# A change to a kernel

A Trainium2 kernel in raw Bass. Each change is traced through the code before it is run; then its result is given, and at the end why.

## The inputs

From the reference program:

~~~python
D_MODEL = 1024
BATCH = 1
SEQ = 512
DEPTH = 1
CHUNK = 64
Q_BLOCK = 128
MEM_LEN = 256
SB_HEADS = 8
SB_HEAD_DIM = 64
SB_W = SB_HEADS * SB_HEAD_DIM
RET_HEADS = 8
RET_QK_DIM = 64
RET_V_DIM = 128
RET_QK_W = RET_HEADS * RET_QK_DIM
RET_V_W = RET_HEADS * RET_V_DIM
ROPE_BASE = 10000.0
IN_SPLITS = (SB_W, SB_W, SB_W, RET_QK_W, RET_QK_W, RET_V_W, RET_V_W, D_MODEL, D_MODEL)
IN_W = sum(IN_SPLITS)
X_HEADS = 4
X_HEAD_DIM = D_MODEL // X_HEADS
N_EXPERTS = 32
TOP_K = 4
D_FF = D_MODEL
SWIGLU_LIMIT = 7.0
SWIGLU_ALPHA = 1.702
EXPERT_BLOCK = 128
NORM_EPS = 1e-5
kernel_name = "hybrid_stickbreak_retention_xattn_moe"
_drawn_inputs = setup_inputs
def setup_inputs(seed: int = 0) -> dict:
    key = jax.random.key(seed)
    ks = jax.random.split(key, 20)
    f32 = jnp.float32
    def w(k, shape, fan_in):
        return jax.random.normal(k, shape, f32) * fan_in ** -0.5
    def gain(k, shape):
        return 1.0 + 0.02 * jax.random.normal(k, shape, f32)
    L = DEPTH
    return {
        "x": jax.random.normal(ks[0], (BATCH, SEQ, D_MODEL), f32),
        "mem": jax.random.normal(ks[1], (BATCH, MEM_LEN, D_MODEL), f32),
        "g_mix": gain(ks[2], (L, D_MODEL)),
        "w_in": w(ks[3], (L, D_MODEL, IN_W), D_MODEL),
        "w_sb_o": w(ks[4], (L, SB_W, D_MODEL), SB_W),
        "w_ret_o": w(ks[5], (L, RET_V_W, D_MODEL), RET_V_W),
        "w_mix_out": w(ks[6], (L, D_MODEL, D_MODEL), D_MODEL),
        "g_xattn": gain(ks[7], (L, D_MODEL)),
        "g_mem": gain(ks[8], (L, D_MODEL)),
        "w_cq": w(ks[9], (L, D_MODEL, D_MODEL), D_MODEL),
        "w_ckv": w(ks[10], (L, D_MODEL, 2 * D_MODEL), D_MODEL),
        "w_co": w(ks[11], (L, D_MODEL, D_MODEL), D_MODEL),
        "g_moe": gain(ks[12], (L, D_MODEL)),
        "w_router": w(ks[13], (L, D_MODEL, N_EXPERTS), D_MODEL),
        "b_router": 0.01 * jax.random.normal(ks[14], (L, N_EXPERTS), f32),
        "w_exp_in": w(ks[15], (L, N_EXPERTS, D_MODEL, 2 * D_FF), D_MODEL),
        "b_exp_in": 0.01 * jax.random.normal(ks[16], (L, N_EXPERTS, 2 * D_FF), f32),
        "w_exp_out": w(ks[17], (L, N_EXPERTS, D_FF, D_MODEL), D_FF),
        "b_exp_out": 0.01 * jax.random.normal(ks[18], (L, N_EXPERTS, D_MODEL), f32),
        "g_final": gain(ks[19], (D_MODEL,)),
    }
def setup_inputs(seed=0):
    import zlib
    import numpy as np
    out = dict(_drawn_inputs(seed))
    spreads = {}
    factors = {'g_xattn': 3.022,
     'g_mem': 4.384,
     'b_exp_in': 37.054,
     'b_exp_out': 42.805,
     'g_final': 8.027,
     'g_moe': 5.034,
     'b_router': 7.202}
    for name, (base, spread) in spreads.items():
        noise = np.random.default_rng([zlib.crc32(name.encode()), seed]).standard_normal(out[name].shape)
        drawn = base * np.exp(spread * noise) if base else spread * noise
        out[name] = __import__('jax').numpy.asarray(drawn.astype(out[name].dtype))
    for name, factor in factors.items():
        out[name] = (out[name] * factor).astype(out[name].dtype)
    return out
~~~

## The kernel

This version passes the check below. Parts that the changes do not touch are left out, as marked.

~~~python
import itertools
from contextlib import ExitStack
import numpy as np
import concourse.bass as bass
from concourse import mybir
ALU = mybir.AluOpType
ACT = mybir.ActivationFunctionType
F32 = mybir.dt.float32
F32R = mybir.dt.float32r
BF16 = mybir.dt.bfloat16
U32 = mybir.dt.uint32
AX = mybir.AxisListType
P = 128
T = 512
TT = T // P
D = 1024
KT = D // P
# ... lines 18 to 22 left out
NE = 32
TOPK = 4
# ... lines 25 to 29 left out
GR = 3
# ... lines 31 to 43 left out
RAW = 4
CH = 2048
PC = CH // 2
SPL = 6
# ... lines 48 to 52 left out
EC = W1 + W2
# ... lines 54 to 58 left out
PAIRS = HEADS // 2
UNITS = [(p, kb) for p in range(PAIRS) for kb in (3, 2, 1, 0)]
# ... lines 61 to 136 left out
def layer_kernel(nc, x, mem, g_mix, w_in, w_sb_o, w_ret_o, w_mix_out, g_xattn, g_mem, w_cq, w_ckv, w_co,
                 g_moe, w_router, b_router, w_exp_in, b_exp_in, w_exp_out, b_exp_out, g_final,
                 c_mats, c_rot, c_dec, c_tok, out):
    slabs, DENSE, outs_total = lay_slabs()
    assert DENSE % RAW == 0
    DP = 2 * DENSE
    h_rows = nc.dram_tensor("h_rows", [T, D], F32, kind="Internal").ap()
    y_main = nc.dram_tensor("y_main", [LAST_ROW, D], F32, kind="Internal").ap()
    y_big, y_small = y_main[0:(BIG - 1) * CAP, :], y_main[(BIG - 1) * CAP:LAST_ROW, :]
    y_over = nc.dram_tensor("y_over", [(NC - NE) * CAP, D], F32, kind="Internal").ap()
    with ExitStack() as ctx:
        def sb(name, shape, dt=F32):
            return ctx.enter_context(nc.sbuf_tensor(name, shape, dt))
        def sem(name):
            return ctx.enter_context(nc.semaphore(name))
        dense = ExitStack()
        def early(name, shape, dt=F32):
# ... lines 154 to 159 stand in the diff
        raw = early("raw", [P, RAW, CH])
        wh = early("wh", [P, SPL, PC], F32R)
        wl = early("wl", [P, SPL, PC], F32R)
        oph = early("oph", [P, KT * T], F32R)
        opl = early("opl", [P, KT * T], F32R)
        acts = early("acts", [P, 3072], F32R)
        bias = early("bias", [P, BC], F32R)
# ... lines 167 to 174 stand in the diff
        ss, rstd = small[:, 24:28], small[:, 28:32]
        msum, mrstd = small[:, 32:34], small[:, 34:36]
        retstat = small[:, 36:60]
# ... lines 178 to 183 left out
        def w_(a, n):
            return work[:, a:a + n]
        def view(a, tiles, n):
            return w_(a, tiles * n).rearrange("p (t n) -> p t n", t=tiles)
        neg_from, neg_ones, rot_swap = (w_(14976 + P * n, P) for n in range(3))
        x_nat = view(0, TT, D)
        q_sb, k_sb, v_sb = view(0, 4, T), view(2048, 4, T), view(4096, TT, 512)
        soft = w_(6144, RING * 1024).rearrange("p (r h n) -> p r h n", r=RING, h=2)
        wts = w_(9216, RING * 1024).rearrange("p (r h n) -> p r h n", r=RING, h=2)
        q_r, k_r, v_r = view(12800, 4, T), view(2560, 4, T), view(4608, TT, D)
        y_r = view(8704, TT, D)
        cosine, sine = w_(0, T), w_(T, T)
        rot_tmp = view(1024, 2, T)
        decay = view(14848, 2, 2 * P)
        scores = view(0, 2, 1280)
        m_sb, m_ret = view(0, KT, T), view(4096, KT, T)
        res = view(8192, TT, D)
        xs2 = view(0, TT, D)
        q_x, k_x, v_x = view(0, KT, T), view(4096, KT, M), view(6144, MT, D)
        mem_nat = view(12288, MT, D)
        prob = view(12288, 4, M)
        prob_t = view(13312, 2, MT * T)
# ... lines 206 to 212 left out
        h_nat = view(0, TT, D)
        h_t = view(4096, 4, T)
        g_moe_b = w_(7168, D)
        mats2 = view(12288, 4, P)
        before, ones, iota, exp_rows = (mats2[:, n, :] for n in range(4))
        fill = {3: mats2[:, 0, 0:CAP], 2: mats2[:, 1, 0:LOW]}
        logit = view(12800, TT, NE)
        before_b, ones_b = (w_(15104 + 64 * n, 64).bitcast(BF16) for n in range(2))
# ... lines 221 to 227 stand in the diff
        for name, n in (("top", 32), ("topi", 32), ("idxf", 16), ("gate", 16), ("gsum", 4), ("grec", 4), ("nmax", 4),
                        ("rk", 16), ("jj", 16), ("rowf", 16), ("rowi", 16), ("oh", 512), ("sel", 128),
                        ("rank", 128), ("slot", 128), ("cnt", 32), ("slots", TT * NC), ("brt", 32), ("tabi", 32),
                        ("nov", 1), ("tokf", 2 * TT),
                        ("jm", 16), ("gate2", 16), ("rowj", 16), ("key", 32), ("ord", 32), ("base", 32), ("shift", 32),
                        ("apart", 16), ("glast", 4), ("rlast", 4), ("glate", 4), ("rlate", 4), ("tmpl", 16)):
# ... lines 234 to 240 stand in the diff
        gate = names["gate"].rearrange("p (t n) -> p t n", t=TT)
        rowi, rowj = names["rowi"].bitcast(U32), names["rowj"].bitcast(U32)
        oh = names["oh"].rearrange("p (t k e) -> p t k e", t=TT, k=TOPK)
        oh2 = moe[:, 1792:2304].rearrange("p (t k e) -> p t k e", t=TT, k=TOPK)
        sel = names["sel"].rearrange("p (t e) -> p t e", t=TT)
        rank = names["rank"].rearrange("p (t e) -> p t e", t=TT)
        slot = names["slot"].rearrange("p (t e) -> p t e", t=TT)
# ... lines 248 to 251 left out
        larger = moe[:, 1792:1792 + NE * NE].rearrange("p (e f) -> p e f", e=NE)
        holder = moe[0:1, 2816:2816 + NE * NE].rearrange("p (e f) -> p e f", e=NE)
        place = moe[:, 3840:3840 + NE]
        place_n = moe[:, 3872:3872 + NE]
        order_f = moe[0:1, 3904:3904 + NE]
        OB = (BLK - 1) * NE
        ov_ex, ov_pos, ov_c = (names["oh"][0:1, OB * n:OB * n + OB] for n in range(3))
        ov_tab = names["oh"][0:1, 3 * OB:3 * OB + OVER]
        def m_(a, n):
            return moe[:, a:a + n]
        xrows = moe[0:CAP, 0:D]
        def x_t(g):
            return m_(1024, KT * 32 * g).rearrange("p (k n) -> p k n", k=KT)
        def act_t(g):
            return m_(3328, g * 256).rearrange("p (h j s n) -> p h j s n", h=2, j=g, s=4)
        glu_s = m_(1792, GR * 256).rearrange("p (j a n) -> p j a n", j=GR, a=2)
        act_n = m_(2560, GR * 256).rearrange("p (j a n) -> p j a n", j=GR, a=2)
        y_sb = m_(4096, GR * 256).rearrange("p (j n) -> p j n", j=GR)
        pick = m_(4864, TT * CAP // 2).bitcast(BF16).rearrange("p (t n) -> p t n", t=TT)
        pick_f = m_(4096, TT * CAP).rearrange("p (t n) -> p t n", t=TT)
        tok_b = m_(5056, TT).bitcast(BF16).rearrange("p (t c) -> p t c", t=TT)
# ... lines 273 to 291 stand in the diff
        op_l = opl[:, :].rearrange("p (t n) -> p t n", t=KT)
        op2_h = op2[:, 0:2048].rearrange("p (t n) -> p t n", t=4)
        op2_l = op2[:, 2048:4096].rearrange("p (t n) -> p t n", t=4)
        opm_h = op2[:, 0:2048].rearrange("p (t n) -> p t n", t=KT)
# ... lines 296 to 298 left out
        w_landed = [sem(f"w_landed{n}") for n in range(RAW)]
        w_ring = [sem(f"w_ring{n}") for n in range(FIRST)] + w_landed[0:SLOTS - FIRST]
        w_hi, w_lo, w_used = sem("w_hi"), sem("w_lo"), sem("w_used")
# ... lines 302 to 311 left out
        z_done, soft_raw, soft_done, zc_done, wexp_done, wts_done, o_done, o_hi, o_lo = (
            sem(n) for n in ("z_done", "soft_raw", "soft_done", "zc_done", "wexp_done", "wts_done", "o_done", "o_hi", "o_lo"))
# ... lines 314 to 317 left out
        n_sq, n_inv, n_sqrt, n_xs = (sem(n) for n in ("n_sq", "n_inv", "n_sqrt", "n_xs"))
# ... lines 319 to 324 left out
        nat_ready, h_stored, b_one, b_hi, b_lo = (sem(n) for n in ("nat_ready", "h_stored", "b_one", "b_hi", "b_lo"))
# ... lines 326 to 339 left out
        def dense_source(g):
# ... lines 341 to 343 left out
            half, name = g - s.chunk0, s.name
            order = list(slabs)
            if order.index(name) < 13:
                src, col = w_in[0], order.index(name)
            else:
                src = {"so": w_sb_o, "ro": w_ret_o, "mo": w_mix_out, "mk": w_ckv, "mv": w_ckv,
# ... lines 350 to 355 stand in the diff
            if c < W1:
                return w_exp_in[0, bass.ds(e, 1), c * P:(c + 1) * P, :].rearrange("o p n -> p (o n)")
            q = c - W1
            return w_exp_out[0, bass.ds(e, 1), 2 * P * q:2 * P * q + 2 * P, :].rearrange("o (p a) n -> p (o a n)", a=2)
        UP0 = DP + W1
        UPS, DOWNS = DP + W1 - W2, DP + W1 + EC
        LAST = DP + NE * EC
# ... lines 363 to 370 left out
        def pair_out_act(act, p):
            act.wait_ge(o_done, 4 * p + 4)
            nc.scalar.activation(op2_h[:, p, :], ps[:, 6, :], ACT.Copy).then_inc(o_hi, 1)
        def cross_hi(act, hd):
            for dt in range(2):
                act.wait_ge(xo_done, 2 * hd + dt + 1)
                nc.scalar.activation(op_h[:, 2 * hd + dt, :], ps[:, 6 + dt, :], ACT.Copy).then_inc(op_hi, 1)
        def pair_out_dve(dve, p):
            dve.wait_ge(o_hi, p + 1)
            nc.vector.tensor_tensor(op2_l[:, p, :], ps[:, 6, :], op2_h[:, p, :], ALU.subtract).then_inc(o_lo, 1)
        def cross_lo(dve, hd):
            for dt in range(2):
                k = 2 * hd + dt
                dve.wait_ge(op_hi, 5 * KT + k + 1)
                nc.vector.tensor_tensor(op_l[:, k, :], ps[:, 6 + dt, :], op_h[:, k, :], ALU.subtract).then_inc(op_lo, 1)
# ... lines 386 to 397 left out
        def _(sp):
            for t in range(TT):
                sp.dma_start(x_nat[:, t, :], x[0, t * P:(t + 1) * P, :]).then_inc(in_x[t], 16)
            for g in range(DENSE):
                if g >= RAW:
                    sp.wait_ge(w_lo, 2 * (g - RAW + 1))
                sp.dma_start(raw[:, g % RAW, :].rearrange("p (a n) -> p a n", a=4),
                             dense_source(g)).then_inc(w_landed[g % RAW], 16)
            def load(e, c, s):
                sp.dma_start(held(s), expert_chunk(e, c)).then_inc(w_ring[s], 16)
# ... lines 408 to 420 stand in the diff
                elif s == FIRST + 2:
                    sp.wait_ge(h_stored, 16 * TT)
                    sp.wait_ge(xt_made, 1)
# ... lines 424 to 427 left out
            def expert_at(n):
                return sp.value_load(order[0:1, bass.ds(n, 1)], min_val=0, max_val=NE - 1)
            def refill(e, c, k, turn=0):
                sp.wait_ge(w_used, turn + (DP + k - SLOTS + 1))
# ... lines 432 to 434 left out
            sp.wait_ge(order_ready, 1)
            with sp.Fori(0, (NE - 2) // TURN) as m:
                some = [expert_at(m * TURN + (1 + i)) for i in range(TURN + 1)]
                for i in range(TURN):
                    for c in range(W1):
                        refill(some[i + 1], c, up_chunk(2 + i, c), m * (TURN * EC))
                    for q in range(W2):
                        refill(some[i], W1 + q, down_chunk(1 + i, q), m * (TURN * EC))
# ... lines 443 to 445 left out
            sp.wait_ge(w_used, DP + CHUNKS - SLOTS)
            load(final, EC - 1, (CHUNKS - 1) % SLOTS)
            sp.wait_ge(route_done, 2)
            n = sp.value_load(n_over, min_val=0, max_val=OVER)
            for tt in range(TT):
                sp.wait_ge(f_last, tt + 1)
                sp.dma_start(out[0, tt * P:(tt + 1) * P, :], o_sb[:, tt, :]).then_inc(stored[tt % 2], 16)
            with sp.If(n > 0):
                sp.wait_ge(row_used, (TT - 1) * TOPK)
                with sp.Fori(0, OVER) as j:
                    with sp.If(j < n):
                        b = sp.value_load(table[0:1, bass.ds(j, 1)], min_val=0, max_val=OB - 1)
                        sp.wait_ge(w_used, j * EC + (DP + NE * EC))
                        for c in range(EC):
                            load(b % NE, c, c)
                sp.wait_ge(stored[0], 32)
                sp.wait_ge(stored[1], 32)
                for tt in range(TT):
                    sp.wait_ge(f_last, TT + tt + 1)
                    sp.dma_start(out[0, tt * P:(tt + 1) * P, :], o_sb[:, tt, :]).then_inc(stored[tt % 2], 16)
                sp.wait_ge(stored[0], 64)
                sp.wait_ge(stored[1], 64)
            sp.wait_ge(stored[0], 32)
            sp.wait_ge(stored[1], 32)
        @block.gpsimd
        def _(pool):
# ... lines 472 to 475 left out
            pool.dma_start(w_(14976, 3 * P).rearrange("p (c n) -> p c n", c=3),
# ... lines 477 to 480 left out
            for step in range(len(UNITS) + 2):
                if step < len(UNITS):
# ... lines 483 to 487 left out
            pool.wait_ge(o_done, len(UNITS))
# ... lines 489 to 498 left out
            pool.dma_start(res, x[0].rearrange("(t p) d -> p t d", p=P)).then_inc(in_res, 16)
# ... lines 500 to 502 left out
            pool.dma_start(w_rt, w_router[0].rearrange("(k p) e -> p k e", p=P)).then_inc(in_rt, 16)
# ... lines 504 to 507 left out
            for r in range(3):
                rows = slice(32 * r, 32 * r + 32)
                pool.dma_start(bias_f[rows, 0:2 * D], b_exp_in[0]).then_inc(in_bias, 16)
                pool.dma_start(bias_f[rows, 2 * D:3 * D], b_exp_out[0]).then_inc(in_bias, 16)
            pool.wait_ge(in_bias, 96)
            nc.gpsimd.tensor_scalar(bias_f[0:96, D:2 * D], bias_f[0:96, D:2 * D], 1.0, None, ALU.add).then_inc(b_one, 1)
            pool.wait_ge(in_rt, 32)
            nc.gpsimd.tensor_tensor(w_rt, w_rt, g_moe_c.unsqueeze(2).to_broadcast([P, KT, NE]), ALU.mult).then_inc(rt_ready, 1)
# ... lines 516 to 559 left out
            pool.wait_ge(w_used, DP + up_chunk(NE - 1, W1))
            pool.wait_ge(gl_made, 1)
            pool.wait_ge(y_stored, (NE - 2) * 64)
            def early_row(u):
                pool.indirect_dma_start(out=y_rows[u], out_offset=None, in_=y_main,
# ... lines 565 to 576 left out
            with pool.If(n > 0):
                pool.wait_ge(at_made, NE)
                pool.wait_ge(n_sq, 18 + TT)
                nc.gpsimd.memset(xrows, 0.0).then_inc(zero_ready, 1)
                pool.wait_ge(zero_stored, 16)
                with pool.Fori(0, OVER) as j:
                    with pool.If(j < n):
# ... lines 584 to 589 left out
                        gather_rows(GR)
# ... lines 591 to 594 left out
                for u in range(TT * TOPK):
                    if u >= ROWS:
                        pool.wait_ge(over_used, u - ROWS + 1)
                    pool.indirect_dma_start(out=y_rows[u % ROWS], out_offset=None, in_=y_over,
                                            in_offset=bass.IndirectOffsetOnAxis(ap=rowj[:, u:u + 1], axis=0)
                                            ).then_inc(row_in[u % ROWS], 16)
                pool.wait_ge(over_used, TT * TOPK)
        @block.scalar
# ... lines 603 to 615 stand in the diff
                    if 2 * s.chunk0 + c + AHEAD < DP:
                        split(2 * s.chunk0 + c + AHEAD)
                    if c in meanwhile:
# ... lines 619 to 621 left out
                for t in range(s.tiles):
                    if t < s.tiles - 1:
                        act.wait_ge(tile_done, s.tile0 + t + 1)
                    else:
                        act.wait_ge(w_used, 2 * (s.chunk0 + s.chunks))
                    f(t).then_inc(tile_out["act"], 1)
            def norm_stats(xv, tiles, acc, rs, sq0, inv_n, junk=ps[:, 6:8, :].rearrange("p a n -> p (a n)")):
                for t in range(tiles):
                    if t:
                        act.wait_ge(n_sq, sq0 + t)
                    nc.scalar.activation(junk, xv[:, t, :], ACT.Square,
                                         accum_out=acc[:, t:t + 1]).then_inc(n_sq, 1)
                act.wait_ge(n_inv, inv_n)
                nc.scalar.activation(rs, rs, ACT.Sqrt).then_inc(n_sqrt, 1)
            def operand_hi(dst, n0, tiles, cols, gain=None, first_tr=0, first=0):
                for k in range(first, tiles):
                    act.wait_ge(tr_done, first_tr + k + 1)
                    src = ps[:, 4 + k % 4, 0:cols]
                    nc.scalar.activation(dst[:, k, :], src, ACT.Copy,
                                         scale=1.0 if gain is None else gain[:, k:k + 1]).then_inc(op_hi, 1)
            act.preload_act_table_set("sqrt_and_others")
            for t in range(TT):
                act.wait_ge(in_x[t], 16)
                if t:
                    act.wait_ge(n_sq, t)
                nc.scalar.activation(ps[:, 0:2, :].rearrange("p a n -> p (a n)"), x_nat[:, t, :], ACT.Square,
                                     accum_out=ss[:, t:t + 1]).then_inc(n_sq, 1)
# ... lines 649 to 658 left out
            def copy(dst, scale=1.0):
                def f(t):
                    return nc.scalar.activation(dst[:, t, :], ps[:, t, 0:dst.shape[2]], ACT.Copy, scale=scale)
# ... lines 662 to 664 left out
            def fill_out(name, dst, t, nth):
# ... lines 666 to 668 left out
                else:
                    act.wait_ge(w_used, 2 * (sl.chunk0 + sl.chunks))
                nc.scalar.activation(dst[:, t, :], ps[:, 7, :], ACT.Copy).then_inc(tile_out["act"], 1)
            act.preload_act_table_set("natural_log_exp_and_others")
            for step in range(len(UNITS) + 3):
                if step < len(UNITS):
                    p, kb = UNITS[step]
# ... lines 676 to 687 left out
                if 2 <= step < len(UNITS) + 2:
                    u = step - 2
                    n_u = T - P * UNITS[u][1]
                    act.wait_ge(zc_done, u + 1)
# ... lines 692 to 713 left out
            for h in range(HEADS):
# ... lines 715 to 718 left out
                for t in range(TT):
                    act.wait_ge(ro_out, 4 * h + t + 1)
                    yv = y_r[:, t, h * P:(h + 1) * P]
                    nc.scalar.activation(yv, yv, ACT.Copy, scale=rs[:, t:t + 1]).then_inc(y_done, 1)
# ... lines 723 to 735 left out
            norm_stats(mem_nat, MT, msum, mrstd, 4, 5, w_(14336, D))
# ... lines 737 to 740 left out
            act.wait_ge(w_used, 2 * slabs["ro1"].chunk0 + 4)
            for k in range(KT):
                act.wait_ge(tile_out["dve"], (slabs["ro0"].out0 if k < 4 else slabs["ro1"].out0 - 4) + k + 1)
                nc.scalar.activation(op_h[:, k, :], m_sb[:, k, :], ACT.Copy).then_inc(op_hi, 1)
# ... lines 745 to 747 left out
            norm_stats(res, TT, ss, rstd, 6, 6)
            for n in range(2):
                def into(t, n=n):
                    return nc.scalar.activation(k_x[:, 4 * n + t, :], ps[:, t, 0:M], ACT.Copy)
                take(f"mk{n}", into)
            for n in range(2):
                def into(t, n=n):
                    return nc.scalar.activation(v_x[:, t, n * 512:(n + 1) * 512], ps[:, t, :], ACT.Copy)
                take(f"mv{n}", into)
            operand_hi(op_h, 32, KT, T, gxat_c, 3 * KT)
            for n in range(2):
                def into(t, n=n):
                    return nc.scalar.activation(q_x[:, 4 * n + t, :], ps[:, t, :], ACT.Copy, scale=XD ** -0.5)
# ... lines 761 to 770 left out
            for part in range(3):
                if part:
                    act.wait_ge(b_lo, part)
                nc.scalar.activation(bias_b[0:96 - 32 * part, :], bias_f[0:96 - 32 * part, :], ACT.Copy).then_inc(b_hi, 1)
            act.preload_act_table_set("sqrt_and_others")
            def squares(half):
# ... lines 777 to 783 stand in the diff
                if k == 4:
                    act.wait_ge(lg_half, 1)
                nc.scalar.activation(h_t[:, k % 4, :], ps[:, ROUTER_BANK[k], :], ACT.Copy).then_inc(ht_out, 1)
            def first_tiles():
# ... lines 788 to 803 left out
            nc.scalar.activation(logit_t, ps[:, 4, :], ACT.Copy).then_inc(lgt_out, 1)
# ... lines 805 to 813 left out
            def x_keep(n, g):
                act.wait_ge(xt_made, n + 1)
                nc.scalar.activation(x_t(g).rearrange("p (b k) n -> p b k n", b=2),
                                     ps[:, 6:8, 0:4 * CAP].rearrange("p b (k n) -> p b k n", k=4)[:, :, :, 0:32 * g], ACT.Copy).then_inc(xt_kept, 1)
# ... lines 818 to 823 left out
            def act_keep(n, g):
                act.wait_ge(at_made, n + 1)
                nc.scalar.activation(act_t(g).rearrange("p h j s n -> p h (j s n)"), ps[:, 6:8, 0:g * P], ACT.Copy,
                                     scale=1.0 / ALPHA).then_inc(at_kept, 1)
            def y_evict(n, g, down_end, stores, y=y_sb):
                act.wait_ge(w_used, down_end)
                if stores is not None:
                    act.wait_ge(y_stored, stores * 64)
                if g > 2:
                    nc.scalar.activation(y[:, 2, :], ps[:, 5, 0:256], ACT.Copy).then_inc(y_third, 1)
                nc.scalar.activation(y[:, 0:2, :], ps[:, 4, :].rearrange("p (j n) -> p j n", j=2), ACT.Copy).then_inc(y_kept, 1)
# ... lines 835 to 854 left out
            def step(p, m, i):
                gate_silu(p, CYCLE[i])
                x_keep(p + 1, CYCLE[(i + 1) % 3])
                y_place(p - 1, CYCLE[i - 1], sorted_place(m, i - 1) if i else m + (BIG - 1), p * EC + (DOWNS - EC))
                act_keep(p, CYCLE[i])
            def last_step(p):
                gate_silu(p, CYCLE[2])
                act.wait_ge(gl_made, 1)
                nc.scalar.activation(gate_l, ps[:, 2, :], ACT.Copy).then_inc(gl_kept, 1)
                nc.scalar.activation(gate_30[:, 0, :], ps[:, 3, :], ACT.Copy).then_inc(gl_kept, 1)
                nc.scalar.activation(gate_30[:, 1:3, :], ps[:, 6:8, :], ACT.Copy).then_inc(gl_kept, 1)
                y_evict(p - 1, CYCLE[1], p * EC + (DOWNS - EC), None, y_30)
                act_keep(p, CYCLE[2])
                act.wait_ge(w_used, LAST)
                nc.scalar.activation(y_last, ps[:, 7, :], ACT.Copy).then_inc(y_kept, 1)
            gate_silu(2, CYCLE[0])
            x_keep(3, CYCLE[1])
            y_place(1, groups(1), 1, EC + DOWNS)
# ... lines 873 to 881 left out
            def last_square(t, more=0):
                nc.scalar.activation(junk, res[:, t, :], ACT.Square,
                                     accum_out=ss[:, t:t + 1]).then_inc(n_sq, 1)
# ... lines 885 to 892 left out
            with act.If(n > 0):
                act.preload_act_table_set("silu_and_others")
                act.wait_ge(zero_ready, 1)
                act.dma_start(y_over.rearrange("(c p) d -> p c d", p=CAP),
                              xrows.unsqueeze(1).to_broadcast([CAP, NC - NE, D])).then_inc(zero_stored, 16)
                with act.Fori(0, OVER) as j:
                    with act.If(j < n):
                        b = act.value_load(table[0:1, bass.ds(j, 1)], min_val=0, max_val=OB - 1)
                        x_keep(j + NE, GR)
                        gate_silu(j + NE, GR)
                        act_keep(j + NE, GR)
                        y_evict(j + NE, GR, j * EC + (LAST + EC), j + (NE - 2))
                        y_send(j + NE, GR, y_over, NC - NE, b)
# ... lines 906 to 908 left out
                    last_square(t, TT)
        @block.vector
        def _(dve):
# ... lines 912 to 919 stand in the diff
                    if 2 * s.chunk0 + c + AHEAD < DP:
                        split(2 * s.chunk0 + c + AHEAD)
                    if c in meanwhile:
# ... lines 923 to 925 left out
                for t in range(s.tiles):
                    if t < s.tiles - 1:
                        dve.wait_ge(tile_done, s.tile0 + t + 1)
                    else:
                        dve.wait_ge(w_used, 2 * (s.chunk0 + s.chunks))
                    f(t).then_inc(tile_out["dve"], 1)
            def norm_scale(xv, dst, tiles, acc, rs, sq_n, inv_n):
                dve.wait_ge(n_sq, sq_n)
                chain(nc.vector.tensor_scalar(rs, acc, 1.0 / D, EPS, ALU.mult, ALU.add))
# ... lines 935 to 939 left out
            def operand_lo(dst, hi, n0, tiles, cols, gain=None, first=0):
                for k in range(first, tiles):
                    dve.wait_ge(op_hi, n0 + k + 1)
                    src = ps[:, 4 + k % 4, 0:cols]
                    if gain is None:
                        ins = nc.vector.tensor_tensor(dst[:, k, :], src, hi[:, k, :], ALU.subtract)
                    else:
                        ins = nc.vector.scalar_tensor_tensor(dst[:, k, :], src, gain[:, k:k + 1], hi[:, k, :],
                                                             ALU.mult, ALU.subtract)
                    ins.then_inc(op_lo, 1)
            for t in range(TT):
                dve.wait_ge(n_sq, t + 1)
                chain(nc.vector.tensor_scalar(rstd[:, t:t + 1], ss[:, t:t + 1], 1.0 / D, EPS, ALU.mult, ALU.add))
# ... lines 953 to 965 left out
            for step in range(len(UNITS) + 3):
                if step < len(UNITS):
                    p, kb = UNITS[step]
# ... lines 969 to 973 left out
                if step < len(UNITS):
                    dve.wait_ge(soft_done, step + 1)
                    if p >= 1 and kb == 3:
                        dve.wait_ge(zc_done, 4 * p)
# ... lines 978 to 981 left out
                    for hh in range(2):
                        high, low = soft_parts(hh, kb)
                        ins = nc.vector.tensor_tensor(low, z[:, hh, :], high, ALU.subtract)
# ... lines 985 to 1017 left out
            def normed(g):
# ... lines 1019 to 1033 left out
                for t in range(TT):
                    yv = y_r[:, t, g * P:(g + 1) * P]
                    nc.vector.scalar_tensor_tensor(yv, bank[:, t, :], mv[:, 0, t:t + 1], yv,
                                                   ALU.subtract, ALU.mult).then_inc(ro_out, 1)
# ... lines 1038 to 1068 left out
            for k in range(KT):
                dve.wait_ge(op_hi, 3 * KT + k + 1)
                nc.vector.tensor_tensor(op_l[:, k, :], m_sb[:, k, :], op_h[:, k, :], ALU.subtract).then_inc(op_lo, 1)
# ... lines 1072 to 1108 left out
            for n in range(2):
# ... lines 1110 to 1113 left out
                if n == 0:
                    for part in range(2):
                        rows = slice(0, 64 - 32 * part)
                        dve.wait_ge(b_hi, part + 1)
                        nc.vector.tensor_tensor(bias_f[rows, :], bias_f[rows, :], bias_b[rows, :], ALU.subtract).then_inc(b_lo, 1)
            dve.wait_ge(n_sq, 18)
# ... lines 1120 to 1342 left out
            def swiglu(n, g, up_end, first=False):
                dve.wait_ge(w_used, up_end)
# ... lines 1345 to 1387 left out
            def add_last(t):
# ... lines 1389 to 1393 left out
                nc.vector.tensor_tensor(res[:, t, :], ps[:, 2 * t:2 * t + 2, :].rearrange("p a n -> p (a n)"), res[:, t, :],
                                        ALU.add).then_inc(last_used, 1)
            def last_rstd(t, more=0):
                dve.wait_ge(n_sq, 19 + t + more)
                chain(nc.vector.tensor_scalar(rstd[:, t:t + 1], ss[:, t:t + 1], 1.0 / D, EPS, ALU.mult, ALU.add))
                chain.wait()
                nc.vector.reciprocal(rstd[:, t:t + 1], rstd[:, t:t + 1]).then_inc(n_inv, 1)
            def last_norm(t, more=0):
                dve.wait_ge(n_sqrt, 8 + t + more)
                nc.vector.scalar_tensor_tensor(o_sb[:, t, :], res[:, t, :], rstd[:, t:t + 1], g_fin_b,
# ... lines 1404 to 1417 left out
            with dve.If(n > 0):
                with dve.Fori(0, OVER) as j:
                    with dve.If(j < n):
                        b = dve.value_load(table[0:1, bass.ds(j, 1)], min_val=0, max_val=OB - 1)
                        choose(b + NE, GR, iota[:, 0:CAP])
                        dve.wait_ge(x_in, j * 16 + (NE - 1) * 16)
                        index(j + NE, GR)
                        swiglu(j + NE, GR, j * EC + (LAST + W1))
                for u in range(TT * TOPK):
# ... lines 1427 to 1431 left out
                    nc.vector.scalar_tensor_tensor(res[:, u // TOPK, :], y_rows[u % ROWS], g2[:, u:u + 1],
                                                   res[:, u // TOPK, :], ALU.mult, ALU.add).then_inc(over_used, 1)
# ... lines 1434 to 1440 left out
        def _(pe):
# ... lines 1442 to 1444 left out
                return nc.tensor.matmul(o, a_lo_, b_hi_, start=False, stop=stop)
            def project(name, oh_, ol_, ready=None, meanwhile={}, free={}):
                s = slabs[name]
# ... lines 1448 to 1454 stand in the diff
                            pe.wait_ge(tile_out[owner], count)
                        if c == 0 and t in free:
                            pe.wait_ge(*free[t])
                        for a in range(2):
# ... lines 1459 to 1464 left out
                            if s.kind == "T":
                                ins = three(o, w_h[:, a, cut], w_l[:, a, cut], oh_[:, k, :], ol_[:, k, :], first, last)
                            else:
                                ins = three(o, oh_[:, k, cut], ol_[:, k, cut], w_h[:, a, :], w_l[:, a, :], first, last)
                        if t == s.tiles - 1:
                            ins.then_inc(w_used, 1)
                        elif c == 2 * s.chunks - 1:
# ... lines 1472 to 1491 left out
            def fill(name, nth, t, half):
                sl = slabs[name]
                if half == 0:
                    pe.wait_ge(tile_out["act"], sl.out0 + nth)
                for c in (2 * half, 2 * half + 1):
                    g = 2 * sl.chunk0 + c
                    if nth == 0:
                        pe.wait_ge(w_lo, g + 1)
                    w_h, w_l = (v[:, g % SPL, :].rearrange("p (a n) -> p a n", a=2) for v in (wh, wl))
                    cut = slice(t * P, (t + 1) * P)
                    for a in range(2):
                        k = 2 * c + a
                        if sl.kind == "T":
                            ins = three(ps[:, 7, :], w_h[:, a, cut], w_l[:, a, cut], op_h[:, k, :], op_l[:, k, :], k == 0, k == KT - 1)
                        else:
                            ins = three(ps[:, 7, :], op_h[:, k, cut], op_l[:, k, cut], w_h[:, a, :], w_l[:, a, :], k == 0, k == KT - 1)
                    if nth == 3:
                        ins.then_inc(w_used, 1)
                    elif c == 3:
                        ins.then_inc(tile_done, 1)
            def z_pair(u):
                p, kb = UNITS[u]
# ... lines 1514 to 1521 left out
            def less_soft(u):
# ... lines 1523 to 1531 left out
                ins.then_inc(zc_done, 1)
# ... lines 1533 to 1548 left out
            for step in range(len(UNITS) + 3):
# ... lines 1550 to 1553 left out
                if step in V_PIECES:
                    nth, half = divmod(V_PIECES.index(step) + 1, 2)
                    fill("sbv", nth, 3 - nth, half)
                if step in R_PIECES:
                    nth, half = divmod(R_PIECES.index(step), 2)
# ... lines 1559 to 1561 left out
            pe.wait_ge(wexp_done, len(UNITS))
# ... lines 1563 to 1642 left out
            def router_transposes(half):
                for t in range(TT):
                    pe.wait_ge(tile_out["dve"], slabs[f"co{half}"].out0 + t + 1)
# ... lines 1646 to 1649 left out
            def router_product(half):
# ... lines 1651 to 1659 left out
                ins.then_inc((lg_half, lgt_done)[half], 1)
# ... lines 1661 to 1709 left out
            def up(n, g, sel, first=False, over=None):
# ... lines 1711 to 1722 left out
                for k in range(KT):
# ... lines 1724 to 1728 left out
                    ins.then_inc(w_used, 1)
            def y_bank(s, j):
                return ps[32 * s:32 * s + 32, 4 + j // 2, j % 2 * 256:j % 2 * 256 + 256]
            def down(n, g, sel, first=False, over=None):
# ... lines 1733 to 1742 left out
                for q in range(W2):
# ... lines 1744 to 1750 left out
                    ins.then_inc(w_used, 1)
            def last_down():
# ... lines 1753 to 1762 left out
                for q in range(W2):
# ... lines 1764 to 1770 left out
                    ins.then_inc(w_used, 1)
# ... lines 1772 to 1808 left out
            def last_rows():
                rows_30()
                pe.wait_ge(diag_ready, TOPK)
                for k in range(TOPK):
                    u = (TT - 1) * TOPK + k
                    pe.wait_ge(row_in[u], 16)
                    ins = gated_rows(TT - 1, k, y_rows[u], stop=(k == TOPK - 1))
# ... lines 1816 to 1824 left out
            pe.wait_ge(b_hi, 3)
# ... lines 1826 to 1857 left out
            with pe.If(n > 0):
                pe.wait_ge(last_used, TT)
                with pe.Fori(0, OVER) as j:
                    with pe.If(j < n):
                        index(j + NE, GR)
                        x_turn(j + NE)
                        up(j + NE, GR, j * 2 + (2 * NE + 1), over=j)
                        act_turn(j + NE, GR, j + (NE + 1))
                        down(j + NE, GR, j * 2 + (2 * NE + 2), over=j)
V_PIECES = (0, 1, 2, 3, 4, 5, 6)
V_DONE = (0, 2, 4, 6)
R_PIECES = (7, 9, 10, 12, 14, 16, 17, 18)
R_DONE = (9, 12, 16, 18)
SPLIT_AT = {1: (5, 6), 7: (6, 7), 8: (7, 8), 10: (8, 9), 12: (9, 10), 18: (10, 13)}
# ... lines 1872 to 1877 stand in the diff
GATED = _S["gr1"].out0 + 4
_INS = ["x", "mem", "g_mix", "w_in", "w_sb_o", "w_ret_o", "w_mix_out", "g_xattn", "g_mem", "w_cq", "w_ckv", "w_co",
        "g_moe", "w_router", "b_router", "w_exp_in", "b_exp_in", "w_exp_out", "b_exp_out", "g_final"]
# ... lines 1881 to 1887 stand in the diff
    for name, a in given.items():
        arrays[f"in_{name}"] = a
        args.append(nc.dram_tensor(f"in_{name}", a.shape, mybir.dt.from_np(a.dtype), kind="ExternalInput").ap())
    args.append(nc.dram_tensor("out_rows", (1, T, D), F32, kind="ExternalOutput").ap())
# ... lines 1892 to 1894 left out
~~~

## The check

Each version is built for the chip and then run in the instruction-level simulator with its race detector on. The run must end, and the outputs must be finite and agree with the reference within bounds. A version can fail by a data race, a semaphore race, a deadlock, NaN or inf, wrong values, a read of memory that it has not written, or a refusal by the build. The simulator fills memory that was never written with NaN and refuses most reads of bytes that still belong to an earlier tile. The race detector takes semaphore waits and drains, with what follows from them, as order. Queue order serves between TensorE's matmuls and transposes, except in the row-tile case below; on another engine it does not order a compute instruction's write after an earlier compute instruction's read, whatever the distance. It also counts as data races, when nothing orders them, two engines on one PSUM bank and 32-partition quadrant, reads included; two matmuls from different row tiles of one tiling mode into one bank and quadrant; and two Pool instructions in which different Q7 cores both read or both write the same 16 partitions, the cores being counted from each operand's start partition. A wait on an engine's compute instruction covers its earlier compute instructions. Most reads of SBUF or PSUM bytes last written under another tensor's name are refused, padding included.

## Change 1, to the kernel above

~~~diff
--- before.py
+++ after.py
@@ -154,6 +154,8 @@
             return dense.enter_context(nc.sbuf_tensor(name, shape, dt))
         ident = sb("ident", [P, P])[:, :]
         small = sb("small", [P, 100])
+        with nc.sbuf_tensor("wend", [P, 4, PC], F32R) as wend_:
+            wend = wend_
         work = sb("work", [P, 15360])
         ps = ctx.enter_context(nc.psum_tensor("ps", [P, 8, 512], F32))
         op2 = early("op2", [P, 4096], F32R)
@@ -167,8 +169,8 @@
         bsel = early("bsel", [P, P], F32R)
         dense.close()
         ring = sb("ring", [P, EC, CH])
-        moe = sb("moe", [P, 8192 + 3 * D])
-        bias_f = moe[:, 8192:8192 + 3 * D]
+        moe = sb("moe", [P, 8192 + 2 * CH])
+        bias_f = work[:, 4096:4096 + 3 * D]
         bias_b = sb("bias_b", [P, 2 * D + D], BF16)
         sel_c = sb("sel_c", [P, 3, 32], BF16)
         gmix_c, gxat_c, gmem_c = (small[:, 8 * n:8 * n + 8] for n in range(3))
@@ -221,7 +223,7 @@
         sel_b = w_(15232, 64).bitcast(BF16).rearrange("p (t e) -> p t e", t=TT)
         g_moe_c = small[:, 0:8]
         logit_t = work[:, 6656:7168]
-        square = w_(0, 4096).rearrange("p (t n) -> p t n", t=8)
+        square = w_(6144, 512)
         ss_more = xmax
         at = 12928
         names = {}
@@ -234,7 +236,7 @@
             names[name] = w_(at, n)
             at += n
         assert at <= 15104
-        w_rt = view(6144, KT, NE)
+        w_rt = names["oh"][:, 0:KT * NE].rearrange("p (k e) -> p k e", k=KT)
         top = names["top"].rearrange("p (t n) -> p t n", t=TT)
         topi = names["topi"].bitcast(U32).rearrange("p (t n) -> p t n", t=TT)
         idxf = names["idxf"].rearrange("p (t n) -> p t n", t=TT)
@@ -273,19 +275,20 @@
         idx = moe[0:CAP, 5060:5061].bitcast(U32)
         sel_now, sel_old, sel_last = (sel_c[0:96, n, :] for n in range(3))
         def held(s):
+            if s in HELD_MOE:
+                return m_(HELD_MOE[s], CH)
             if s < FIRST:
-                return ring[:, s, :] if s < EC else m_(5120 + CH * (s - EC), CH)
+                return ring[:, HELD_RING[s], :]
             return w_((4096, 6144, 2048)[s - FIRST], CH)
         pick_l = w_(1536, T).rearrange("p (t h n) -> p t h n", t=TT, h=2)
         gate_l = m_(5120, T)
         y_last = m_(5632, 512)
         junk = m_(0, D)
         pick_30 = w_(0, TT * GR * P).rearrange("p (t j s n) -> p t j s n", t=TT, j=GR, s=4)
-        gate_30 = m_(9216, GR * T).rearrange("p (j n) -> p j n", j=GR)
+        gate_30 = ring[:, 11, 0:GR * T].rearrange("p (j n) -> p j n", j=GR)
         y_30 = m_(6144, GR * 256).rearrange("p (j n) -> p j n", j=GR)
         gate_d = [names["oh"][:, P * k:P * k + P] for k in range(TOPK)]
-        y_rows = [w_(0, D), w_(D, D)] + [ring[:, s, D * a:D * a + D] for s in range(6, 12) for a in range(2)] + [
-            m_(7168, D), m_(8192, D)]
+        y_rows = [w_(0, D), w_(D, D)] + [ring[:, s, D * a:D * a + D] for s in range(4, 11) for a in range(2)]
         g_fin_b = w_(5120, D)
         o_sb = view(0, TT, D)
         op_h = oph[:, :].rearrange("p (t n) -> p t n", t=KT)
@@ -350,6 +353,10 @@
                        "cq": w_cq, "co": w_co}[name[:2]][0]
                 col = int(name[2]) + (2 if name[:2] == "mv" else 0)
             return src[half * 512:(half + 1) * 512, col * 512:(col + 1) * 512].rearrange("(a p) n -> p a n", p=P)
+        def half_hi(g):
+            return wend[:, g - (DP - 2), :] if g >= DP - 2 else wh[:, g % SPL, :]
+        def half_lo(g):
+            return wend[:, 2 + g - (DP - 2), :] if g >= DP - 2 else wl[:, g % SPL, :]
         def landed_early(slot):
             return 0 if slot < FIRST else 16 * len(range(slot - FIRST, DENSE, RAW))
         def expert_chunk(e, c):
@@ -408,13 +415,12 @@
             for s in range(SLOTS):
                 if s == 0:
                     sp.wait_ge(w_used, 2 * (slabs["mv1"].chunk0 + slabs["mv1"].chunks))
-                elif 2 <= s < 6:
-                    sp.wait_ge(w_lo, 2 * (DENSE - RAW + s - 1))
-                elif s == 6:
-                    sp.wait_ge(w_used, DP)
-                elif s == EC + 1:
-                    sp.wait_ge(b_hi, 3)
-                    sp.wait_ge(b_lo, 2)
+                elif s == 2:
+                    sp.wait_ge(zc_done, len(UNITS))
+                elif 4 <= s < 8:
+                    sp.wait_ge(w_lo, 2 * (DENSE - RAW + s - 3))
+                elif s in (8, 10, 12, 14):
+                    sp.wait_ge(w_used, DP - 14 + s)
                 elif s == FIRST:
                     sp.wait_ge(nat_ready, TT)
                     sp.wait_ge(lg_done, 1)
@@ -603,13 +609,12 @@
         def _(act):
             chain = Chain(act, act_chain)
             def split(g):
-                slot = g % SPL
                 c = g // 2
                 if g % 2 == 0:
                     act.wait_ge(w_landed[c % RAW], 16 * (c // RAW + 1))
-                if g >= SPL:
+                if SPL <= g < DP - 2:
                     act.wait_ge(w_used, g - SPL + 1)
-                nc.scalar.activation(wh[:, slot, :], raw[:, c % RAW, g % 2 * PC:(g % 2 + 1) * PC], ACT.Copy).then_inc(w_hi, 1)
+                nc.scalar.activation(half_hi(g), raw[:, c % RAW, g % 2 * PC:(g % 2 + 1) * PC], ACT.Copy).then_inc(w_hi, 1)
             def take(name, f, meanwhile={}):
                 s = slabs[name]
                 for c in range(2 * s.chunks):
@@ -777,7 +782,9 @@
                 acc = (ss, ss_more)[half]
                 for t in range(TT):
                     act.wait_ge(tile_out["dve"], slabs[f"co{half}"].out0 + t + 1)
-                    nc.scalar.activation(square[:, 4 * half + t, :], res[:, t, half * 512:(half + 1) * 512], ACT.Square,
+                    if half or t:
+                        act.wait_ge(n_sq, 10 + 4 * half + t)
+                    nc.scalar.activation(square, res[:, t, half * 512:(half + 1) * 512], ACT.Square,
                                          accum_out=acc[:, t:t + 1]).then_inc(n_sq, 1)
             def router_tile(k):
                 act.wait_ge(ht_done, k + 1)
@@ -912,8 +919,7 @@
             chain = Chain(dve, dve_chain)
             def split(g):
                 dve.wait_ge(w_hi, g + 1)
-                slot = g % SPL
-                nc.vector.tensor_tensor(wl[:, slot, :], raw[:, g // 2 % RAW, g % 2 * PC:(g % 2 + 1) * PC], wh[:, slot, :], ALU.subtract).then_inc(w_lo, 1)
+                nc.vector.tensor_tensor(half_lo(g), raw[:, g // 2 % RAW, g % 2 * PC:(g % 2 + 1) * PC], half_hi(g), ALU.subtract).then_inc(w_lo, 1)
             def take(name, f, meanwhile={}):
                 s = slabs[name]
                 for c in range(2 * s.chunks):
@@ -1448,7 +1454,7 @@
                 for c in range(2 * s.chunks):
                     g = 2 * s.chunk0 + c
                     pe.wait_ge(w_lo, g + 1)
-                    w_h, w_l = (v[:, g % SPL, :].rearrange("p (a n) -> p a n", a=2) for v in (wh, wl))
+                    w_h, w_l = (v.rearrange("p (a n) -> p a n", a=2) for v in (half_hi(g), half_lo(g)))
                     for t in range(s.tiles):
                         if c == 0 and s.bank_free[t]:
                             owner, count = s.bank_free[t]
@@ -1872,6 +1878,8 @@
 OFF = {3: 0, 2: 128, 1: 384, 0: 768}
 OFFA = {0: 0, 1: 512, 2: 896, 3: 1152}
 ROUTER_BANK = (4, 5, 6, 7, 5, 6, 7, 0)
+HELD_RING = {0: 0, 1: 1, 4: 2, 5: 3, 6: 4, 7: 5, 8: 6, 9: 9, 10: 7, 11: 10, 12: 8, 13: 11}
+HELD_MOE = {2: 8192, 3: 8192 + CH, 14: 5120}
 TR_RET = 2 * KT
 _S, _N, _O = lay_slabs()
 MIXED = _S["mo1"].out0 + 4
@@ -1881,7 +1889,7 @@
 def kernel(**inputs):
     import concourse.bacc as _bacc
     from concourse.bass_utils import run_bass_kernel_spmd as _run
-    nc = _bacc.Bacc("TRN2", target_bir_lowering=False, num_devices=1)
+    nc = _bacc.Bacc("TRN2", target_bir_lowering=False, num_devices=1, dynamic_dma_scratch_size=8192)
     arrays, args = {}, []
     given = {name: np.ascontiguousarray(inputs[name]) for name in _INS}
     given.update(constant_tables())
~~~

### Trace

1. Hunks in order.
 - `wend` [P,4,1024] F32R is allocated and freed before `work`, so it shares bytes with `work[:, 0:4096]`.
 - `moe` grows from 11264 to 12288 columns; `bias_f` moves from `moe` to `work[:, 4096:7168]`.
 - `square` becomes one buffer, `w_(6144, 512)`; `w_rt` moves into `oh`.
 - `held` uses slot tables; `gate_30` moves to ring 11 and `y_rows` to ring 4..10.
 - `half_hi`/`half_lo` send the last two weight halves to `wend`.
 - SP's load waits are rewritten; the waits `b_hi` 3 and `b_lo` 2 go.
 - ACT and DVE `split` and PE `project` use the new halves; the `w_used` wait is dropped for the last two.
 - `squares` gains `n_sq` waits; the DMA scratch becomes 8192.

2. Space in bytes. `ident` 128, `small` 100, `work` 15360, `ring` 24576, `moe` 12288, `bias_b` 1536 and `sel_c` 48 columns sum to 54036, or 216144 B. The old sum was 212048 B. The Trainium skill's SBUF page gives 224 KiB per partition less a 16 KiB descriptor scratch, about 208 KiB, so unseen tensors took at most about 800 B. If 8192 is the scratch in bytes per partition, about 216 KiB are left and the growth fits.

3. Overlay. From the end of `work`: `op2` 0..4096, `raw` ..12288, `wh` ..18432, `wl` ..24576, `oph`/`opl` ..32768, `acts` ..35840, then `bias`. Hence ring 0,1 = `op2`; 2..5 = `raw`; 6..8 = `wh`; 9..11 = `wl`; `moe` 8192..11264 = `acts`.

4. Do the SP waits match? The slabs have 26 (w_in) + 2 (so) + 6·4 = 52 chunks, so `DENSE` = 52 and `DP` = 104. Slot 4 goes to ring 2 = `raw[0]` and waits `w_lo` 2·49 = 98: chunk 48 is split, and 48 % 4 = 0. Slot 7 waits 104. Slot 8 (ring 6, wh 0,1) and slot 9 (ring 9, wl 0,1) follow `w_used` 98; the last halves in ring slots 0,1 are 96 and 97, since 96 % 6 = 0. Slots 10,11 wait 100 for halves 98,99; slots 12,13 wait 102 for 100,101. Slot 14 waits 104 before touching `opl`. All match.

5. Slots 2,3 cover `acts` and the first 1024 columns of `bias`. SP is past the mv1 `w_used` wait, and `zc_done` is waited too. Other users of `acts` and `bias` stand in omitted lines, so nothing is concluded against this.

6. Is `wend` written over live `q_x` (`work` 0..4096)? Halves 102,103 skip `w_used`. Under the old wait, half 102 needed `w_used` 97, meaning half 96 of co0 was consumed, which needs `cross_hi` for all heads. That split therefore stands after `cross_hi` on ACT, whose last `act.wait_ge(xo_done, 2 * hd + dt + 1)` is 8 and covers PE's earlier reads. DVE's `half_lo` follows `w_hi`. Ordered.

7. Does `work` overwrite `wend` before PE reads it? The old `square` at 0..4096 would have, but it moved. `h_nat` comes after `n_sq` 18, whose last square needs the last co1 tile, and that waits `w_used` 104. Closed, for names too.

8. Pool writes `bias_f` over `k_x` (4096..6144) and part of `v_x` (6144..8192). The passing `w_rt` DMA already went to 6144, inside `v_x`, and precedes the bias DMAs, so the pool wait before it had to cover the cross product. The wait itself is omitted. New `w_rt`: `oh` starts at 12928+172 = 13100, inside `prob`/`prob_t`, dead at the same point; `oh` is rewritten only after the router product.

9. Tail buffers. After `w_used` DP+376, chunks 376..383 remain, in slots 16,17,0..5. Under the new tables these are work 6144 and 2048, ring 0,1, `moe` 8192 and 10240, and ring 2,3. `y_rows` in ring 4..10 (2+14 = 16 entries) and `gate_30` in ring 11 avoid them all. Slot 14 at `moe` 5120 last held chunk 374, already used.

10. `bias_f` against its new neighbours on ACT: `square` (6144..6656), `h_t` (4096..6144) and `logit_t` (6656..7168) lie inside it. ACT reads it in three parts; part 2 is `bias_f[0:32, :]` after `act.wait_ge(b_lo, part)` = 2, and raises `b_hi` to 3. DVE's subtractions are ordered by `b_lo` 2, and ACT's parts 0,1 by DVE's waits `b_hi` 1,2 before it. What orders part 2's own read?

11. After it ACT runs `preload_act_table_set`, then `squares(0)` with t = 0. `if half or t:` skips the new `n_sq` wait there. The remaining wait is `tile_out["dve"]` ≥ co0.out0+1. On DVE the subtractions stand after four omitted lines inside `for n in range(2)`, apparently the co takes, and wait `b_hi` only to 2. No printed DVE wait reaches `b_hi` 3; PE's `pe.wait_ge(b_hi, 3)` comes far later. So the first `square` writes rows 0..31 of `work` 6144..6656, `bias_f` columns 2048..2560, with no printed wait covering the read by part 2.

12. Does ACT's queue close it? The Trainium skill calls ScalarE's queue strict FIFO, but the check states that queue order does not put a compute instruction's write after an earlier compute instruction's read on such an engine. A table load is not a semaphore wait; whether the preload carries a drain is not printed. If `router_tile(0)` comes first, its `h_t[0]` write hits `bias_f` columns 0..512, and `ht_done` derives from the same co0 `tile_out`. From t = 1, `n_sq` 11 does cover part 2 (4+2+4 = 10 earlier counts).

13. The old layout kept `bias_f` in `moe`, away from `square` and `h_t`, so this pair is new. It is a write after read with no waited path, present on every schedule, and the values would most likely come out right. Everything else closed or rests on omitted lines. The forecast is a data race on `work` between ACT's last bias read and its first router-stage write; an omitted ACT wait or a drain at the table load would reverse it.

Verdict before the run: it fails with a data race (chance of passing: 30 in 100).

### Result

The version failed with a data race.

~~~text
RaceCondition: Single-core race (core 0)
WRITE(work) without proper synchronization with prior op READ(work) which is Activation instruction #367, but this WRITE is only synchronized with Activation instructions through #366.
Prior Instruction I-2061 : ACT Activation wait:S[b_lo]>=2 out=[dt.bfloat16@bias_b_set:[[3072, 32], [1, 3072]]] in=[dt.float32@work_set+4096:[[15360, 32], [1, 3072]], 0, 1, 0] func=ActivationFunctionType.Copy  update:S[b_hi]++1
Current Instruction I-2064 : ACT Activation wait:S[tile_out_dve]>=25 out=[dt.float32@work_set+6144:[[15360, 128], [1, 512]], dt.float32@small_set+24:[[100, 128], [1, 1]]] in=[dt.float32@work_set+8192:[[15360, 128], [1, 512]], 0, 1, 0] func=ActivationFunctionType.Square  update:S[n_sq]++1
~~~

## Trying a fix

Steps 10 and 11 found this: I-2061 is part 2's read of `bias_f` (`work` 4096..7168, `b_lo` 2, raising `b_hi`), I-2064 is `squares(0)` at t = 0 writing `work` 6144..6656. ACT must wait for `b_hi` 3 before any write there, `h_t` and `logit_t` included.

~~~diff
--- before.py
+++ after.py
@@ -778,4 +778,5 @@
                     act.wait_ge(b_lo, part)
                 nc.scalar.activation(bias_b[0:96 - 32 * part, :], bias_f[0:96 - 32 * part, :], ACT.Copy).then_inc(b_hi, 1)
+            act.wait_ge(b_hi, 3)
             act.preload_act_table_set("sqrt_and_others")
             def squares(half):
~~~

The wait follows the three increments on ACT itself, so it cannot starve, and it puts part 2's read before every later ACT write. SP's loads into work 4096 and 6144 come after `nat_ready` and `lg_done`, which likely derive from those writes. No space or count changes. The remaining risk is a second fault later on, among the tail buffers, ring tables or moved `oh` use that rest on omitted lines. Chance of passing: 77 in 100.

The patched version passed the check.

The run confirms that an ACT wait for `b_hi` 3 removes the reported race, and the check met no second fault behind it on the paths that it ran; the patched version was not run on a chip. It cures the fault. No hunk was tested alone.

## Why change 1 failed

The deciding rule is the check's: off TensorE, queue order does not put a compute instruction's write after an earlier compute instruction's read. Before the change `bias_f` lay in `moe` and `square` in `work`, so no wait was needed.

Harm on a chip is unlikely. The Trainium skill's PSUM page gives ScalarE a strict FIFO queue; its ScalarE page gives about 0.833 ns per element and about 93 ns overlap between back-to-back ACTIVATEs. Column 2559 is read 512 elements, about 427 ns, before part 2 ends.

The trace in hindsight. Steps 10 and 11 decided it and hold: `t = 0` skips the new wait, and no printed DVE wait reaches `b_hi` 3.

Step 11's "apparently the co takes" and step 8's pool wait rested on left-out lines, as did the order of `squares` and `router_tile` in step 12. Step 8's inference was also too wide: the old `w_rt` overlapped only 256 columns of `v_x`, which does not show that the wait covered the whole cross product. Step 6 has a gap of the same kind: half 96 feeds only k = 0 and 1, which `cross_hi` fills for head 0, so the printed lines do not show that consuming it needs `cross_hi` for all heads.

The result settles step 12's doubt: whatever the preload emits, the detector took no order from it. Step 12's other pair, the `h_t[0]` write, was only conditional. In the patched version the wait stands right after the bias parts, so it covers that write whichever of the two comes first.

To carry over. When a change moves two buffers onto the same bytes, list every read of the old content, including, on any engine but TensorE, the writing engine's own last read, and find a wait or a drain that covers each read before the first overwrite; check the first trip of a loop whose wait is conditional.
